# A change to a kernel

A Trainium2 kernel in raw Bass. Each change is traced through the code before it is run; then its result is given, and at the end why.

## The inputs

From the reference program:

~~~python
D_MODEL = 1024
BATCH = 1
SEQ = 256
DEPTH = 2
DEC_BATCH = 1
DEC_SEQ = 1024
PAST_LEN = 512
GRID_W = 64
HEAD_DIM = 64
NA_HEADS = 4
NA_KH = 8
NA_KW = 16
DIFF_HEADS = 4
DIFF_QK_DIM = 32
DIFF_V_DIM = 2 * DIFF_QK_DIM
FNET_GROUPS = 4
FNET_GROUP_DIM = 64
SWA_HEADS = 4
SWA_KV_HEADS = 2
SWA_WINDOW = 128
D_FF = 4 * D_MODEL
Q_BLOCK = 128
ROPE_BASE = 10000.0
NORM_EPS = 1e-6
NEG_INF = -1e30
NA_WIDTH = NA_HEADS * HEAD_DIM
DIFF_QK_WIDTH = DIFF_HEADS * 2 * DIFF_QK_DIM
DIFF_WIDTH = DIFF_HEADS * DIFF_V_DIM
FNET_WIDTH = FNET_GROUPS * FNET_GROUP_DIM
SWA_WIDTH = SWA_HEADS * HEAD_DIM
SWA_KV_WIDTH = SWA_KV_HEADS * HEAD_DIM
MIX_WIDTH = NA_WIDTH + DIFF_WIDTH + FNET_WIDTH + SWA_WIDTH
IN_WIDTH = 3 * NA_WIDTH + 2 * DIFF_QK_WIDTH + DIFF_WIDTH + FNET_WIDTH + SWA_WIDTH + 2 * SWA_KV_WIDTH
kernel_name = 'hybrid_diffusion_prefix_trunk_step'
~~~

The reference program's inputs, by name, type and shape:

~~~text
x_prompt: float32 [1, 256, 1024]
x_sample: float32 [1, 1024, 1024]
cache_na_k: float32 [1, 2, 512, 4, 64]
cache_na_v: float32 [1, 2, 512, 4, 64]
cache_diff_k: float32 [1, 2, 512, 4, 64]
cache_diff_v: float32 [1, 2, 512, 4, 64]
cache_swa_k: float32 [1, 2, 512, 2, 64]
cache_swa_v: float32 [1, 2, 512, 2, 64]
c: float32 [1, 1024]
c_ctx: float32 [1024]
w_ada: float32 [2, 1024, 6144]
b_ada: float32 [2, 6144]
norm1_g: float32 [2, 1024]
norm2_g: float32 [2, 1024]
w_in: float32 [2, 1024, 2304]
na_rpb: float32 [2, 4, 15, 31]
diff_lq1: float32 [2, 32]
diff_lk1: float32 [2, 32]
diff_lq2: float32 [2, 32]
diff_lk2: float32 [2, 32]
diff_subln_g: float32 [2, 64]
w_fourier: float32 [2, 256, 256]
swa_sink: float32 [2, 4]
w_out: float32 [2, 1024, 1024]
w_mlp1: float32 [2, 1024, 4096]
w_mlp2: float32 [2, 4096, 1024]
final_g: float32 [1024]
~~~

## The kernel

This version passes the check below. Parts that the changes do not touch are left out, as marked.

~~~python
import math
from collections import namedtuple
from contextlib import ExitStack
import numpy as np
import concourse.bass as bass
from concourse import mybir
F32 = mybir.dt.float32
F32R = mybir.dt.float32r
ALU = mybir.AluOpType
ACT = mybir.ActivationFunctionType
AX = mybir.AxisListType
P = 128
D = 1024
KT = D // P
SEQ, LAT, PAST, DEPTH = 256, 1024, 512, 2
HALF = LAT // 2
TOK = LAT + SEQ
KEYS = LAT + PAST + SEQ
GRID_W, NA_KH, NA_KW = 64, 8, 16
ROWS = LAT // GRID_W
HD = 64
# ... lines 22 to 26 left out
CHUNKS = [(0, 512), (512, 512), (1024, 256)]
NCH = len(CHUNKS)
UW = 256
FS = float(32) ** -0.5
QS = float(HD) ** -0.5
# ... lines 32 to 38 stand in the diff
NADA, NADA1 = 12, 4
def constants():
    c = {}
    eye = np.eye(P, dtype=np.float32)
    i = np.arange(P)
    c["ident"] = eye
# ... lines 45 to 50 left out
    a = 2.0 * np.pi * (np.outer(np.arange(SEQ), np.arange(SEQ)) % SEQ) / SEQ
    c["dft_ctx"] = np.stack([np.cos(a), np.sin(a)]).astype(np.float32) / np.float32(math.sqrt(SEQ * HD))
    a = 2.0 * np.pi * (np.outer(np.arange(HALF), np.arange(HALF + 1)) % LAT) / LAT
# ... lines 54 to 56 left out
    fold = fold.astype(np.float32) / np.float32(math.sqrt(LAT * HD))
# ... lines 58 to 61 left out
    rope = np.zeros((2, 2, P, LAT), np.float32)
    t = np.arange(LAT)
    for kind, d in enumerate((32, HD)):
# ... lines 65 to 67 left out
        for r in range(P):
# ... lines 69 to 71 left out
            rope[kind, 0, r] = np.cos(a)
            rope[kind, 1, r] = np.sin(a) * (-1.0 if j % n < half else 1.0)
    c["rope"] = rope
# ... lines 75 to 97 left out
def attention_jobs():
    jobs, v = [], 0
    for kind, heads in (("B", [(h, s) for h in range(4) for s in range(2)]), ("A", [(h, 0) for h in range(4)]),
                        ("D", [(h, 0) for h in range(4)])):
        for h, s in heads:
            for c in range(NCH):
                jobs.append((kind, h, s, c, v))
            v += 1
    return jobs
def row_pieces(kind, c):
    out = []
    if c == 2:
        return [(t, 0, LAT + PAST, SEQ, None) for t in range(2)]
    for t in range(4):
        tt = 4 * c + t
        if kind == "B":
            out += [(t, s, 512 * s, 512, None) for s in range(3)]
        elif kind == "A":
            k0, n = (0 if tt < 2 else LAT // 2, 256) if at_edge(tt) else ((tt - 2) * P, 320)
            out += [(t, s, k0 + n * s, n, table_col(tt, k0 // GRID_W, False) + n * s) for s in range(2)]
            out += [(t, 2, LAT, PAST, None)]
        else:
            lo, hi = max(tt - 1, 0), min(tt + 1, LAT // P - 1)
            out += [(t, 0, lo * P, (hi - lo + 1) * P, (lo - tt + 1) * P), (t, 1, LAT, PAST, None)]
    return out
def key_steps(kind, c):
    if c == 2:
        return [(LAT + PAST + P * k, 0, SEQ, None) for k in range(2)]
    out = [(LAT + P * k, 0, 512, None) for k in range(PAST // P)]
    for kt in range(LAT // P):
        if kind == "B":
            out.append((kt * P, 0, 512, None))
            continue
        if kind == "A":
            ts = [t for t in range(4) if (kt // 4 == c if at_edge(4 * c + t) else abs(4 * c + t - kt) <= 2)]
        else:
            ts = [t for t in range(4) if abs(4 * c + t - kt) <= 1]
        if ts:
            q0, n = ts[0] * P, len(ts) * P
            tab = kt if kind == "A" else (4 * c + ts[0] - kt + 1) * P
            out.append((kt * P, q0, n, tab))
    return out
def bias_segments(c, kt, q0, n):
    ts = range(4 * c + q0 // P, 4 * c + (q0 + n) // P)
    runs = [[t for t in ts if at_edge(t) == e] for e in (True, False)]
    return [((r[0] - ts[0]) * P, len(r) * P, table_col(r[0], 2 * kt, True)) for r in runs if r]
# ... lines 144 to 149 left out
PIECES = sum(n_pieces(j) for j in range(NJ))
STEPS = sum(n_steps(j) for j in range(NJ))
PIECE0 = [sum(n_pieces(i) for i in range(j)) for j in range(NJ + 1)]
STEP0 = [sum(n_steps(i) for i in range(j)) for j in range(NJ + 1)]
# ... lines 154 to 178 left out
MAXIMA_AT = [piece_slot(PIECE0[j + 1] - 1) for j in range(NJ)]
ROW_AT = [-1 if MAXIMA_AT[j] < 0 and j == 0 else max(MAXIMA_AT[j] + 1, STEP0[j] - ROW_LEAD) for j in range(NJ)]
assert all(ROW_AT[j] < STEP0[j] for j in range(NJ)) and sorted(ROW_AT) == ROW_AT
TAKE_AT = [STEP0[j + 1] + LAG for j in range(NJ)]
def in_groups():
# ... lines 184 to 209 stand in the diff
GROUPS = in_groups()
# ... lines 211 to 229 stand in the diff
        _x["hi"] = _h
# ... lines 231 to 246 stand in the diff
              for w in range(2)]
STRIPS = [[(8, 49, 0, 1, NA_KW), (0, 8, 0, 0, NA_KW), (57, 7, 48, 0, NA_KW)],
          [(7, 49, 0, 1, NA_KW), (0, 7, 1, 1, 8), (56, 8, 49, 1, 8), (0, 16, 0, 0, 8), (48, 16, 56, 0, 8)]]
def check_strips():
    col = np.arange(GRID_W)
    cstart = np.clip(col - NA_KW // 2, 0, GRID_W - NA_KW)
    cmask = (col[None, :] >= cstart[:, None]) & (col[None, :] < cstart[:, None] + NA_KW)
# ... lines 254 to 263 left out
ADD0 = [sum(1 for a in ADDS if a[0] < j) for j in range(NJ + 1)]
HEAD_DMAS = [7 if JOBS[v * NCH][0] == "B" else 4 for v in range(16)]
HEAD_IN = [16 * sum(HEAD_DMAS[u] for u in range(v + 1) if u % 2 == v % 2) for v in range(16)]
HEAD_ALL = [HEAD_IN[14], HEAD_IN[15]]
REST_DMAS = [(0 if JOBS[v * NCH][0] == "B" else 2) + (3 if JOBS[v * NCH][2] == 0 else 0) for v in range(16)]
REST_IN = [16 * sum(REST_DMAS[u] for u in range(v + 1) if u % 2 == v % 2) for v in range(16)]
REST_ALL = [REST_IN[14], REST_IN[15]]
FIRST_D = [j[0] for j in JOBS].index("D")
PAIRS = [v for v in range(NV) if JOBS[v * NCH][0] != "B" and JOBS[v * NCH][1] % 2 == 1]
# ... lines 273 to 276 left out
D_JOBS = [j for j in range(NJ) if JOBS[j][0] == "D"]
T_USES = [sum(1 for i in range(NT) if i % 2 == b) for b in range(2)]
N_USES = [sum(1 for i in range(NN) if i % 2 == b) for b in range(2)]
R_USES = [sum(1 for i in range(NR) if i % 2 == b) for b in range(2)]
# ... lines 281 to 288 left out
NX = 6 * D // NB
# ... lines 290 to 292 left out
CACHE_AT = [g["i"] for g in GROUPS if g["form"] == "cache"]
U_GROUPS = [[g["i"] for g in GROUPS if g["unit"] == u] for u in range(NU_IN)]
LOAD_AT = [{U_GROUPS[u][0]: u + 2 for u in range(NU_IN - 2)} for _ in range(DEPTH)]
LO_AT = [{U_GROUPS[u][3]: u + 2 for u in range(NU_IN - 2)} for _ in range(DEPTH)]
for _t, _u, _at in ((LOAD_AT, 3, 10), (LOAD_AT, 4, U_GROUPS[2][2]), (LO_AT, 2, 9), (LO_AT, 3, U_GROUPS[2][1]),
                    (LO_AT, 4, U_GROUPS[2][7])):
    for _l in range(DEPTH):
        _t[_l] = {i: u for i, u in _t[_l].items() if u != _u}
        _t[_l][_at] = _u
ADA_AT = {U_GROUPS[0][0] + n - 4: n for n in range(NADA1, NADA)}
Temps = namedtuple("Temps", "sq xr std rstd total")
def trunk(nc, I, O):
    ctx = ExitStack()
    ctx.enter_context(nc.allow_non_contiguous_dma(reason="small vectors are laid over the partitions"))
    def sem(name):
        return ctx.enter_context(nc.semaphore(name))
# ... lines 309 to 319 left out
    def put(name, shape, dt=F32):
        ap, cur["c"] = at(name, shape, dt, cur["c"])
        cur["c"] = -(-cur["c"] // 32) * 32
        return ap
# ... lines 324 to 327 left out
    for s in range(3):
        a, o = at(f"w_hi{s}", [P, 2048], F32R, W0 + s * 16384)
        b, _ = at(f"w_lo{s}", [P, 2048], F32R, o)
        w_hi.append(a)
        w_lo.append(b)
    stage, _ = at("stage", [P, 2048], F32, W0 + 3 * 16384)
    ident = put("ident", [P, P])
# ... lines 335 to 362 left out
    temps = [Temps(sq, xr, std, rstd, [sq_sum]), Temps(sq, xr, std, rstd, fin_sum)]
    t16 = [at(f"border{i}", [P, 512], F32, W0 + 2048 * i)[0] for i in range(8)]
    temps.append(Temps(t16[0:2], t16[2:4], t16[4], t16[5:7], [t16[7], rstd[1]]))
    zf = [put(f"zf{i}", [P, 512]) for i in range(2)]
    z_hi = [put(f"z_hi{i}", [P, 512], F32R) for i in range(2)]
# ... lines 368 to 373 stand in the diff
    rp2 = [put(f"rp2{i}", [P, 512]) for i in range(2)]
    zr = [put("zr0", [P, 512])]
    assert cur["c"] <= TMP2
    tmp()
    nx_w = put("nx_w", [P, KT, NX])
# ... lines 379 to 388 left out
    w_hi.append(a)
    w_lo.append(b)
    ada_w = []
    off = H0
    for s in range(4):
        a, off = at(f"ada_w{s}", [P, KT, 512], F32, off)
        ada_w.append(a)
    m_row, _ = at("m_row", [P, 4, 512], F32, TMP2 + 16384)
    ada_h = [at(f"ada_h{i}", [P, KT // 2, 512], F32, W0 + 32768 + 8192 * i)[0] for i in range(2)]
    x_nat, off = at("x_nat", [P, TOK // P, D], F32, W0)
# ... lines 399 to 402 left out
    dft_x, off = at("dft_x", [P, 2, SEQ // P, SEQ], F32, off)
    g_cs, off = at("g_cs", [P, 2, 2, 256], F32, off)
    fc_e, off = at("fc_e", [P, FKT, 256], F32, off)
    fc_x, off = at("fc_x", [P, SEQ // P, 256], F32, off)
# ... lines 407 to 414 left out
    for s in range(2):
        for lst, nm, shp, dt in ((q1, "q1", [P, TOK], F32R), (q2, "q2", [96, TOK], F32R), (k1, "k1", [P, KEYS], F32R),
                                 (k2, "k2", [96, KEYS], F32R), (vv, "vv", [P, KEYS // P, P], F32)):
            a, off = at(f"{nm}_{s}", shp, dt, off)
            lst.append(a)
    NP_RING = 5
    prob = []
    for s in range(NP_RING):
        a, off = at(f"prob{s}", [P, 512], F32, off)
        prob.append(a)
# ... lines 425 to 429 left out
    for s in range(2):
        for lst, nm in ((na_q, "na_q"), (na_k, "na_k")):
            a, off = at(f"{nm}{s}", [P, TABLE], F32, off)
            lst.append(a)
# ... lines 434 to 437 left out
    for s in range(2):
        a, off = at(f"sb{s}", [P, 512], F32, off)
        sb.append(a)
# ... lines 441 to 461 left out
    y_nat, _ = at("y_nat", [P, TOK // P, D], F32, W0)
    bank = ctx.enter_context(nc.psum_tensor("bank", [P, 8, 512], F32))
    def scratch(name, shape):
        return nc.dram_tensor(name, shape, F32).ap()
    s_q = {k: scratch(f"s_q{k}", [2, 256, TOK]) for k in "ABD"}
    s_k = {k: scratch(f"s_k{k}", [2, 256 if k != "D" else P, KEYS]) for k in "ABD"}
    s_v = scratch("s_v", [TOK, 1024])
    s_o = scratch("s_o", [2, D, TOK])
# ... lines 470 to 487 left out
    n_acc = sem("n_acc")
    n_sq, n_squ, n_std, n_rs, n_t, n_hi, n_lo = (sem("n_sq"), sem("n_squ"), sem("n_std"), sem("n_rs"), sem("n_t"),
                                                 sem("n_hi"), sem("n_lo"))
    z_full = sem("z_full")
    zf_rdy, rp_full, rp_1, rp_2, zr_rdy, zhi_rdy, zlo_rdy = (sem("zf_rdy"), sem("rp_full"), sem("rp_1"), sem("rp_2"),
# ... lines 493 to 498 stand in the diff
    f_in = sem("f_in")
    f_flip, f_fold = sem("f_flip"), sem("f_fold")
    f_gp, f_g, f_full, f_ev, f_o, f_hi, f_lo = (sem("f_gp"), sem("f_g"), sem("f_full"), sem("f_ev"), sem("f_o"), sem("f_hi"),
                                                sem("f_lo"))
# ... lines 503 to 525 left out
    def settle(e):
        e.sem_inc(seen, 1)
    def barrier(e, k):
        settle(e)
        e.drain().then_inc(phase, 1)
        e.wait_ge(phase, 5 * k)
        settle(e)
    SLOT_OUT = [2, 3, 0, 1]
    def unit_slot(n, l=0):
        if n < NU_IN:
            return (n + l) % 3
        if n < NU_IN + NU_OUT:
            return SLOT_OUT[n - NU_IN]
        b, down = divmod(n - NU_IN - NU_OUT, 2)
        return 2 if down else b % 2
    def unit_prev(n):
        if n < NU_IN:
            return max(n - 3, 1) if n >= 3 else None
        if n < NU_IN + NU_OUT + 3:
            return None
        return n - 2 if (n - NU_IN - NU_OUT) % 2 else n - 4
    def hi_unit(pool, l, n, slot, prev):
# ... lines 548 to 550 left out
        settle(pool)
# ... lines 552 to 555 left out
    def load_unit(sp, l, n, src):
        sp.wait_ge(wlo_rdy, l * U_LAYER + n + 1)
        sp.dma_start(stage.rearrange("p (k n) -> p k n", k=src.shape[1]), src).then_inc(stage_full, 16)
# ... lines 559 to 577 left out
        c0, n = CHUNKS[c]
# ... lines 579 to 581 left out
    def square_apart(act, nn, c, x, k):
        c0, n = CHUNKS[c]
# ... lines 584 to 586 left out
        elif acc0(nn, c) + max(x - 2, 0):
# ... lines 588 to 603 left out
    def root(act, nn, c):
# ... lines 605 to 607 left out
        act.activation(temps_of(nn).std[:, :n], bank[:, sum_bank(nn, c), :n], ACT.Sqrt, bias=eps_c, scale=1.0 / D
                       ).then_inc(n_std, 1)
    def upper_norm(act, nn, c, k):
        c0, n = CHUNKS[c]
# ... lines 612 to 630 left out
        c0, n = CHUNKS[c]
# ... lines 632 to 642 left out
        c0, n = CHUNKS[c]
# ... lines 644 to 660 left out
    def _(sp):
        for dst, src in ((ident, I["k_ident"]), (cond[:, :, 0], I["c"].rearrange("b (k p) -> p (b k)", p=P)),
                         (cond[:, :, 1], I["c_ctx"].rearrange("(k p) -> p k", p=P)), (ones, I["k_ones"][:, 0:P]),
                         (pair, I["k_pair"])):
            sp.dma_start(dst, src).then_inc(const_in, 16)
        for t in range(TOK // P):
            src = I["x_sample"][0, t * P:(t + 1) * P] if t < LAT // P else I["x_prompt"][0, t * P - LAT:(t + 1) * P - LAT]
            sp.dma_start(x_nat[:, t], src).then_inc(xin[t // 4], 16)
# ... lines 669 to 683 left out
        for dst, src in ((headsum, I["k_headsum"]), (swap, I["k_swap"].rearrange("s p n -> p s n")),
                         (fin_a[:, :, 0], I["final_g"].rearrange("(k p) -> p k", p=P))):
            sp.dma_start(dst, src).then_inc(late_in, 16)
        sp.dma_start(s_ones, I["k_ones"][0:1, :]).then_inc(ones_in, 16)
        for l in range(DEPTH):
# ... lines 689 to 692 left out
            for i, nm in enumerate(("diff_lq1", "diff_lk1", "diff_lq2", "diff_lk2")):
                sp.dma_start(lam_v[:, i], bass.AP(tensor=I[nm].tensor, offset=l * 32, ap=[[0, P], [1, 32]])
# ... lines 695 to 700 left out
            load_unit(sp, l, 0, w_in_v[l, :, :, 0:UW])
            if l == 0:
                sp.wait_ge(xt_full, FT)
                sp.wait_ge(cond_d, 3)
                load_ada_half(NADA1, 0)
                load_ada_half(NADA1, 1)
# ... lines 707 to 712 stand in the diff
                    what, kind, row = g["dst"]
                    dst = (s_q if what == "q" else s_k)[kind]
                    for part, src in ((0, z_hi[s]), (1, z_lo[s])):
                        sp.dma_start(dst[part, row:row + P, g["col"]:g["col"] + g["n"]],
                                     src[:, :g["n"]].bitcast(F32)).then_inc(z_out[s], 16)
# ... lines 718 to 737 stand in the diff
                    if x or l:
                        sp.wait_ge(z_full, l * NG + (CACHE_AT[x - 1] if x else 0) + 1)
                    b = GROUPS[CACHE_AT[x]]
                    sp.dma_start(cache_n, cache_src[b["kind"]][0, l].rearrange("(t p) h d -> p t (h d)", p=P)[
                        :, :, b["row"]:b["row"] + P]).then_inc(cache_in, 16)
                if g["i"] in LOAD_AT[l]:
                    u = LOAD_AT[l][g["i"]]
                    load_unit(sp, l, u, w_in_v[l, :, :, u * UW:(u + 1) * UW])
                if l == 0 and ADA_AT.get(g["i"], 0) > NADA1:
                    load_ada_half(ADA_AT[g["i"]], 0)
                    load_ada_half(ADA_AT[g["i"]], 1)
                if g["form"] == "rope":
                    r = g["ri"]
                    if r == 0:
                        sp.wait_ge(n_lo, l * (2 * NCH * KT) + (NCH * KT + CREDIT))
                        if l:
                            settle(sp)
                            sp.wait_ge(nx_mods, 4)
                    sp.wait_ge(rp_1, l * NR + r + 1)
                    sp.wait_ge(rp_2, l * NR + r + 1)
                    kd = 0 if g["kind"] == "B" else 1
                    sp.dma_start(rope_t[r % 2], I["k_rope"][kd, :, :, g["c"] * 512:(g["c"] + 1) * 512].rearrange(
                        "s p n -> p s n")).then_inc(rope_in[r % 2], 16)
                if g["i"] >= 1:
                    store(GROUPS[g["i"] - 1])
            store(GROUPS[-1])
            if l == 0:
                sp.wait_ge(ones_in, 16)
            for s in range(2):
# ... lines 767 to 772 stand in the diff
                sp.dma_start(fc_n, fc[0:HALF].rearrange("(t p) n -> p t n", p=P)).then_inc(f_in, 16)
                sp.dma_start(fc_r[:, 0:FKT - 1], fc[HALF + 1:LAT + 1 - P].rearrange("(t p) n -> p t n", p=P)).then_inc(f_in, 16)
                sp.dma_start(fc_r[0:P - 1, FKT - 1], fc[LAT + 1 - P:LAT]).then_inc(f_in, 16)
                sp.dma_start(fc_r[P - 1:P, FKT - 1], fc[0:1]).then_inc(f_in, 16)
                sp.dma_start(flip, I["k_flip"]).then_inc(f_in, 16)
                sp.dma_start(fc_h, fc[HALF:HALF + 1]).then_inc(f_in, 16)
                sp.dma_start(fc_x, fc[LAT:TOK].rearrange("(t p) n -> p t n", p=P)).then_inc(f_in, 16)
# ... lines 780 to 785 left out
            def load_head(v):
# ... lines 787 to 790 left out
                S = head_in[b]
                if kind == "B":
                    r0 = h * 64 + half * 32
                    parts_q = [(0, 0), (32, 1), (64, 0)]
                    parts_k = [(0, 0), (32, 0), (64, 1)]
                    for (row, part), (rk, pk) in zip(parts_q, parts_k):
                        sp.dma_start(q1[b][row:row + 32].bitcast(F32), s_q["B"][part, r0:r0 + 32]).then_inc(S, 16)
                        sp.dma_start(k1[b][rk:rk + 32].bitcast(F32), s_k["B"][pk, r0:r0 + 32]).then_inc(S, 16)
                    sp.dma_start(k1[b][96:97].bitcast(F32), ones_row(KEYS)).then_inc(S, 16)
                else:
                    r0 = h * 64
                    rk = h * 64 if kind == "A" else (h // 2) * 64
                    for part in range(2):
                        sp.dma_start(q1[b][part * 64:part * 64 + 64].bitcast(F32), s_q[kind][part, r0:r0 + 64]
                                     ).then_inc(S, 16)
                        sp.dma_start(k1[b][part * 64:part * 64 + 64].bitcast(F32), s_k[kind][0, rk:rk + 64]
                                     ).then_inc(S, 16)
                    sp.dma_start(q2[b][0:64].bitcast(F32), s_q[kind][0, r0:r0 + 64]).then_inc(rest_in[b], 16)
                    sp.dma_start(k2[b][0:64].bitcast(F32), s_k[kind][1, rk:rk + 64]).then_inc(rest_in[b], 16)
            def load_values(v):
                kind, h, half, _, _ = JOBS[v * NCH]
                S, vb = rest_in[v % 2], h % 2
                if half == 0:
                    if h >= 2 or kind != "B":
                        sp.wait_ge(pv_done, l * STEPS + STEP0[(v - 1) * NCH])
                    c0 = {"A": h * 64, "B": 256 + h * 64, "D": 896 + (h // 2) * 64}[kind]
                    cache = {"A": I["cache_na_v"], "B": I["cache_diff_v"], "D": I["cache_swa_v"]}[kind]
                    hk = h // 2 if kind == "D" else h
                    vs = slice(vb * 64, vb * 64 + 64)
                    sp.dma_start(vv[vb][:, 0:8, vs], s_v[0:LAT, c0:c0 + 64].rearrange("(t p) d -> p t d", p=P)
                                 ).then_inc(S, 16)
                    sp.dma_start(vv[vb][:, 8:12, vs], cache[0, l, :, hk].rearrange("(t p) d -> p t d", p=P)
                                 ).then_inc(S, 16)
                    sp.dma_start(vv[vb][:, 12:14, vs], s_v[LAT:TOK, c0:c0 + 64].rearrange("(t p) d -> p t d", p=P)
                                 ).then_inc(S, 16)
# ... lines 826 to 849 left out
            def store_out(kind, h2, c):
# ... lines 851 to 853 left out
                r0 = {"A": 0, "B": 256, "D": 768}[kind] + h2 * P
                sp.wait_ge(ao_l, l * NAO + i + 1)
                for part, src in ((0, ao_hi[s]), (1, ao_lo[s])):
                    sp.dma_start(s_o[part, r0:r0 + P, c0:c0 + n], src[:, :n].bitcast(F32)).then_inc(ao_out[s], 16)
# ... lines 858 to 863 left out
            for v in range(NV):
# ... lines 865 to 867 left out
                if kind == "A" and 1 <= h < 3:
                    sp.wait_ge(s1_max, l * PIECES + PIECE0[v * NCH])
                    settle(sp)
# ... lines 871 to 878 left out
                if v == 1:
                    sp.wait_ge(toe_in, (l + 1) * TOE_DMAS * 16)
                    sp.wait_ge(b_init, l * 4 + 4)
                    settle(sp)
# ... lines 883 to 888 left out
                if v * NCH == FIRST_D:
                    sp.wait_ge(s1_max, l * PIECES + PIECE0[FIRST_D])
                    settle(sp)
                    sp.wait_ge(s2_add, l * NADD + ADD0[FIRST_D])
                    settle(sp)
                if kind == "D" and h < 2:
# ... lines 895 to 900 left out
            store_out("B", 0, 0)
# ... lines 902 to 942 left out
        for t in range(TOK // P):
            sp.wait_ge(y_ev, y_ev_at(t))
            dst = O["y_sample"][0, t * P:(t + 1) * P] if t < LAT // P else O["y_prompt"][0, t * P - LAT:(t + 1) * P - LAT]
            sp.dma_start(dst, y_nat[:, t]).then_inc(y_out, 16)
# ... lines 947 to 949 left out
    def _(pool):
        pool.sem_inc(mhi_rdy, CREDIT)
        pool.sem_inc(rp_2, CREDIT)
        for l in range(DEPTH):
# ... lines 954 to 957 left out
            def turned(g):
                r = g["ri"]
                pool.wait_ge(zf_rdy, l * NR + r + 1)
                pool.wait_ge(rope_in[r % 2], l * R_USES[r % 2] * 16 + (r // 2 + 1) * 16)
                pool.wait_ge(zr_rdy, l * NR + r + 1)
                pool.tensor_tensor(rp2[r % 2], zf[r % 2], rope_t[r % 2][:, 0], ALU.mult).then_inc(rp_2, 1)
            for g in GROUPS:
                if g["i"] and GROUPS[g["i"] - 1]["form"] == "rope":
                    turned(GROUPS[g["i"] - 1])
                if g.get("first_of_unit") and g["unit"] + 2 < NU_IN:
# ... lines 968 to 970 left out
                    elif u == 2:
# ... lines 972 to 976 left out
            def scale(v):
# ... lines 978 to 981 left out
                if kind != "B":
                    done = sum(1 for p in PAIRS if p < v) * NCH
# ... lines 984 to 986 left out
                    settle(pool)
                    pool.tensor_tensor(o_ad[o], raw, rden[o], ALU.mult).then_inc(o_mul, 1)
                elif half == 0:
                    pool.tensor_tensor(o_b[o, h // 2], raw, rden[o], ALU.mult).then_inc(o_mul, 1)
                else:
                    pool.wait_ge(o_mul, l * NV + v)
                    settle(pool)
# ... lines 994 to 996 left out
            for v in range(NV):
                scale(v)
            pool.wait_ge(sn_o, l * 6 + 6)
            pool.wait_ge(ao_l, (l + 1) * NAO)
            for u in range(NU_OUT):
                if u == 1:
                    for s in range(NCH):
                        pool.wait_ge(ao_out[s], (l + 1) * (NAO // NCH) * 32)
                        settle(pool)
                if u == 2:
                    pool.wait_ge(f_o, (l + 1) * NCH * 2)
                n = NU_IN + u
# ... lines 1009 to 1013 left out
            n = NU_IN + NU_OUT
# ... lines 1015 to 1020 left out
            def hidden(b, bb, c):
                n_ = CHUNKS[c][1]
                for m in range(2):
# ... lines 1024 to 1027 left out
                    settle(pool)
                    pool.tensor_scalar(m_hi[buf][:, m, :n_], m_f[m][:, :n_], 1.0, 0.0, ALU.mult, ALU.add
                                       ).then_inc(mhi_rdy, 1)
            def block_(b, bb, last):
                for c in range(NCH):
                    hidden(b, bb, c)
                    if c == 0 and not last:
                        u = NU_IN + NU_OUT + b * 2 + 2
# ... lines 1036 to 1038 left out
                if not last:
                    u = NU_IN + NU_OUT + b * 2 + 3
# ... lines 1041 to 1060 left out
    def _(act):
# ... lines 1062 to 1065 left out
        act.activation(cond_t[:, 0], cond, ACT.Exp, scale=-1.0).then_inc(cond_e, 1)
        def expand(l, h, r, strip):
            row = BR * GRID_W
            o, n, i, st, w = strip
            src = bass.AP(tensor=(I["na_rpb"] if r == 0 else I["na_rpb_rev"]).tensor,
                          offset=(l * 4 + h) * BR * BC + (i - o) + NA_KW - 1, ap=[[BC, BR], [st - 1, n], [1, w]])
            dst = bass.AP(tensor=s_toe.tensor, offset=((l * 4 + h) * 2 + r) * GRID_W * row + o * row + i,
                          ap=[[GRID_W, BR], [row + st, n], [1, w]])
            act.dma_start(dst, src).then_inc(toe_in, 16)
        def copy_rows(n):
# ... lines 1076 to 1080 left out
            act.activation(m_row[0:98, n % 4], bank[0:98, 2 + n % 2 if n < NADA1 else 7, :], ACT.Copy).then_inc(ada_copied, 1)
# ... lines 1082 to 1092 left out
        for l in range(DEPTH):
            def upper(g, src):
                s = g["hi"] % 2
                if g["hi"] >= 2:
                    act.wait_ge(z_out[s], l * T_USES[s] * 32 + (g["hi"] // 2) * 32)
                act.activation(z_hi[s][:, :g["n"]], src[:, :g["n"]], ACT.Copy, scale=g.get("scale", 1.0)
                               if g["form"] != "rope" else 1.0).then_inc(zhi_rdy, 1)
# ... lines 1100 to 1105 stand in the diff
                    r = g["ri"]
# ... lines 1107 to 1113 stand in the diff
                    act.activation(vn[s], src[:, :UW], ACT.Copy).then_inc(vn_rdy, 1)
                if g["i"] and GROUPS[g["i"] - 1]["form"] == "rope":
                    p = GROUPS[g["i"] - 1]
                    act.wait_ge(zr_rdy, l * NR + p["ri"] + 1 + CREDIT)
                    upper(p, zr[0])
            if l == 0:
                root(act, 0, 2)
                for k in range(KT):
                    upper_norm(act, 0, 0, k)
            for k in range(KT):
                upper_norm(act, l * 2, 1, k)
            for g in GROUPS:
# ... lines 1126 to 1150 left out
            def max_row(j):
                kind, _, _, c, v = JOBS[j]
                c0, n = CHUNKS[c]
                r, dst = (96, q1[v % 2]) if kind == "B" else (64, q2[v % 2])
                act.wait_ge(m_rowp, l * NJ + j + 1)
                act.activation(dst[r:r + 1, c0:c0 + n], bank[r:r + 1, 7, :n], ACT.Copy, scale=-1.0).then_inc(m_rdy, 1)
            def exponentials(j, i):
# ... lines 1158 to 1162 left out
                if tab is None:
                    act.wait_ge(s2_full, l * STEPS + si + 1)
                    src = bank[:, 2 + si % 3, :n]
                else:
                    a = ADD_INDEX[(j, i)]
                    act.wait_ge(s2_add, l * NADD + a + 1)
                    src = sb[a % 2][:, :n]
                act.activation(prob[si % NP_RING][:, :n], src, ACT.Exp, scale=FS if kind == "B" else 1.0
# ... lines 1171 to 1180 left out
            def upper_out(idx, src, n):
# ... lines 1182 to 1184 left out
                act.activation(ao_hi[s][:, :n], src, ACT.Copy).then_inc(ao_h, 1)
# ... lines 1186 to 1189 left out
            def take(j):
# ... lines 1191 to 1195 left out
                act.activation(o_raw[v % 2][:, c0:c0 + n], bank[:, 5 + j % 2, :n], ACT.Copy).then_inc(o_free, 1)
            max_row(0)
            for s in range(STEPS + LAG + 1):
# ... lines 1199 to 1203 left out
                if s < STEPS and i == 0 and JOBS[j][0] == "D":
# ... lines 1205 to 1214 left out
            for x in range(2 * NCH):
                n = CHUNKS[x // 2][1]
                act.wait_ge(sn_full, l * 6 + x + 1)
                act.activation(sn_t[x][:, :n], bank[:, x % 2, :n], ACT.Sqrt, bias=eps_c, scale=1.0 / HD).then_inc(sn_std, 1)
            def transformed(x):
                act.wait_ge(f_full, l * 7 + x + 1)
                act.activation(f_ab[x][:, 0:HALF], bank[:, 2 + x], ACT.Copy).then_inc(f_ev, 1)
# ... lines 1222 to 1225 left out
            def upper_fourier(c):
                c0, n = CHUNKS[c]
                for m in range(2):
                    act.wait_ge(f_o, (l * NCH + c) * 2 + m + 1)
                    act.activation(h_hi[:, 4 + m, c0:c0 + n], bank[:, (0 if c == 1 else 6) + m, :n], ACT.Copy).then_inc(f_hi, 1)
# ... lines 1231 to 1234 left out
            for m in range(2):
                act.wait_ge(f_full, l * 7 + 4 + m + 1)
                act.activation(f_col[:, m:m + 1], bank[:, m, 0:1], ACT.Copy).then_inc(f_ev, 1)
# ... lines 1238 to 1242 left out
            for x in range(4):
                act.wait_ge(f_full, l * 7 + 7)
                act.activation(f_ab[x][:, HALF:HALF + SEQ], bank[:, 2 + x, :SEQ], ACT.Copy).then_inc(f_ev, 1)
# ... lines 1246 to 1276 left out
            def row(i):
# ... lines 1278 to 1280 left out
                act.activation(y_nat[:, 4 * c:4 * c + n // P, k * P:(k + 1) * P],
                               bank[:, i % 4, :n].rearrange("p (t f) -> p t f", f=P), ACT.Copy).then_inc(y_ev, 1)
# ... lines 1283 to 1305 left out
    def _(dve):
# ... lines 1307 to 1321 left out
        dve.tensor_copy(ident_r, ident).then_inc(identr_rdy, 1)
# ... lines 1323 to 1338 left out
        for l in range(DEPTH):
# ... lines 1340 to 1370 left out
            def lower(g, src, scale):
                s = g["hi"] % 2
                n = g["n"]
                dve.wait_ge(zhi_rdy, l * NT + g["hi"] + 1)
                dve.scalar_tensor_tensor(out=z_lo[s][:, :n], in0=src[:, :n], scalar=scale, in1=z_hi[s][:, :n].bitcast(F32),
                                         op0=ALU.mult, op1=ALU.subtract).then_inc(zlo_rdy, 1)
            def evacuate(g):
                if g["form"] in ("t", "cache"):
                    lower(g, bank[:, g["i"] % 4], g.get("scale", 1.0))
                if g["i"] and GROUPS[g["i"] - 1]["form"] == "rope":
                    p = GROUPS[g["i"] - 1]
                    r = p["ri"]
                    dve.wait_ge(rp_full, l * NR + r + 1 + CREDIT)
                    dve.wait_ge(rope_in[r % 2], l * R_USES[r % 2] * 16 + (r // 2 + 1) * 16)
                    dve.tensor_tensor(rp1, bank[:, 4 + r % 2], rope_t[r % 2][:, 1], ALU.mult).then_inc(rp_1, 1)
                    dve.wait_ge(rp_1, l * NR + r + 1 + CREDIT)
                    dve.wait_ge(rp_2, l * NR + r + 1 + CREDIT)
# ... lines 1388 to 1435 left out
            def piece(j, p):
# ... lines 1437 to 1446 left out
                src = bank[:, gi % 2, :n]
                if tab is None:
                    dve.tensor_reduce(mp[j % 2][:, t, x:x + 1], src, AX.X, ALU.max).then_inc(s1_max, 1)
# ... lines 1450 to 1596 left out
            def block_(b, bb, last):
# ... lines 1598 to 1604 left out
                if not last:
                    lo_unit(dve, l, NU_IN + NU_OUT + b * 2 + 2, (bb + 1) % 2)
# ... lines 1607 to 1611 left out
                if not last:
                    lo_unit(dve, l, NU_IN + NU_OUT + b * 2 + 3, 2)
# ... lines 1614 to 1663 left out
    def _(pe):
# ... lines 1665 to 1669 left out
        for i in range(FT):
# ... lines 1671 to 1676 left out
            for t in range(nt):
                mm = pe.transpose(bank[:, 4 + i % 2, t * P:(t + 1) * P], x_nat[:, 4 * c + t, k * P:(k + 1) * P], ident)
# ... lines 1679 to 1688 left out
        def columns(n):
            pe.wait_ge(ada_copied, n + 1)
            for j in range(4):
                x = (n * 4 + j) * 2
                mm = pe.matmul(bank[:, 1 if n < NADA1 else 6, x:x + 2], m_row[0:BIAS_ROW + 1, n % 4, j * P:(j + 1) * P],
                               pair[0:BIAS_ROW + 1], start=True, stop=True)
            mm.then_inc(ada_cols, 1)
        for n in range(NADA1):
# ... lines 1697 to 1702 left out
            if n:
                columns(n - 1)
        columns(NADA1 - 1)
        def ada_late(n):
            if n > NADA1:
                columns(n - 1)
# ... lines 1709 to 1719 left out
        for l in range(DEPTH):
            def in_group(g):
                i = g["i"]
                if i >= 4:
                    p = GROUPS[i - 4]
                    if p["form"] == "rope":
# ... lines 1726 to 1738 stand in the diff
                if g.get("first_of_unit"):
                    pe.wait_ge(wlo_rdy, l * U_LAYER + u + 1 + 1)
                s = unit_slot(u, l)
                for k in range(KT):
                    if g["form"] == "n":
                        t = slice(g["t"] * P, (g["t"] + 1) * P)
                        w = slice(k * UW, (k + 1) * UW)
                        x, mm = three(out, h_hi[:, k, t], h_lo[:, k, t], w_hi[s][:, w], w_lo[s][:, w], k == 0, k == KT - 1)
                    else:
                        w = slice(k * UW + g["m"] * P, k * UW + (g["m"] + 1) * P)
# ... lines 1749 to 1751 left out
                    if k == 0 and g.get("first_of_unit"):
                        x.then_inc(w_used, 1)
                mm.then_inc(z_full, 1)
            def swapped(g):
                r = g["ri"]
                pe.wait_ge(zf_rdy, l * NR + r + 1)
                pe.wait_ge(rp_1, l * NR + r + 1)
                pe.matmul(bank[:, 4 + r % 2], swap[:, 0 if g["kind"] == "B" else 1], zf[r % 2], start=True, stop=True
# ... lines 1760 to 1770 left out
            for g in GROUPS:
                if l == 0 and g["i"] - 2 in ADA_AT:
                    ada_late(ADA_AT[g["i"] - 2])
                if l == 0 and g["i"] == U_GROUPS[2][0]:
                    columns(NADA - 1)
                if g["unit"] == 0 and g["m"] == 0:
# ... lines 1777 to 1784 left out
                if GROUPS[g["i"] - 1]["form"] == "rope":
                    swapped(GROUPS[g["i"] - 1])
# ... lines 1787 to 1789 left out
            def piece(j, p):
# ... lines 1791 to 1798 left out
                rows = 96 if kind == "B" else P
# ... lines 1800 to 1810 left out
            def scores(j, i):
# ... lines 1812 to 1823 left out
                if kind == "B":
# ... lines 1825 to 1829 left out
            def values(j, i):
# ... lines 1831 to 1837 left out
                if i == 0 and kind == "D":
                    d = sum(1 for x in JOBS[:j] if x[0] == "D")
# ... lines 1840 to 1843 left out
                pe.matmul(ob[:, q0:q0 + n], vv[h % 2][:, key0 // P], prob[si % NP_RING][:, :n],
                          start=(i == 0 and kind != "D"), stop=(i == len(steps) - 1)).then_inc(pv_done, 1)
# ... lines 1846 to 1915 left out
            for m2 in range(2):
                mixed(bank[:, 6 + m2, :SEQ], m2, lambda x: f_ab[x][:, HALF:HALF + SEQ], True).then_inc(f_o, 1)
            for q, (c, u, m) in enumerate(OUT_GROUPS):
                c0, n = CHUNKS[c]
                s = unit_slot(NU_IN + u)
                if c == 0 and m == 0:
                    pe.wait_ge(wlo_rdy, l * U_LAYER + NU_IN + u + 1 + 1)
# ... lines 1923 to 1947 left out
            def block_(b, bb):
                def up(c):
                    c0, n = CHUNKS[c]
                    s = bb
                    if c == 0:
                        pe.wait_ge(wlo_rdy, l * U_LAYER + b * 2 + (NU_IN + NU_OUT + 1 + 1))
# ... lines 1954 to 1965 left out
                def down(c):
                    n = CHUNKS[c][1]
                    buf = (bb * 3 + c) % 2
                    if c == 0:
                        pe.wait_ge(wlo_rdy, l * U_LAYER + b * 2 + (NU_IN + NU_OUT + 2 + 1))
# ... lines 1971 to 2009 left out
_OUTS = [("y_prompt", (1, SEQ, D)), ("y_sample", (1, LAT, D)), ("o_na_k", (1, DEPTH, SEQ, 4, HD)),
         ("o_na_v", (1, DEPTH, SEQ, 4, HD)), ("o_df_k", (1, DEPTH, SEQ, 4, HD)), ("o_df_v", (1, DEPTH, SEQ, 4, HD)),
         ("o_sw_k", (1, DEPTH, SEQ, 2, HD)), ("o_sw_v", (1, DEPTH, SEQ, 2, HD))]
def kernel(**inputs):
# ... lines 2014 to 2019 left out
    I = {n: nc.dram_tensor("in_" + n, a.shape, F32, kind="ExternalInput").ap() for n, a in arrays.items()}
    O = {n: nc.dram_tensor("out_" + n, shape, F32, kind="ExternalOutput").ap() for n, shape in _OUTS}
# ... lines 2022 to 2024 left out
~~~

## The check

Each version is built for the chip and then run in the instruction-level simulator with its race detector on. The run must end, and the outputs must be finite and agree with the reference within bounds. A version can fail by a data race, a semaphore race, a deadlock, NaN or inf, wrong values, a read of memory that it has not written, or a refusal by the build. The simulator fills memory that was never written with NaN and refuses most reads of bytes that still belong to an earlier tile.

## Change 1, to the kernel above

~~~diff
--- before.py
+++ after.py
@@ -32,7 +32,7 @@
 NU_IN, NU_OUT, NB = W_IN // UW, D // UW, D_FF // UW
 U_LAYER = NU_IN + NU_OUT + 2 * NB
 IN_UNITS = [("t", "A", "q"), ("t", "A", "k"), ("n", "na_v", 0), ("t", "B", "q"), ("t", "B", "k"), ("n", "df_v", 256),
-            ("n", "fc", 512), ("t", "D", "q"), ("s", "D", "k")]
+            ("n", "fc", 512), ("t", "D", "q"), ("t", "D", "kv")]
 BR, BC = 2 * NA_KH - 1, 2 * NA_KW - 1
 CREDIT = 2
 BIAS_ROW = 100
@@ -184,26 +184,43 @@
     gs = []
     caches = [dict(form="cache", kind=kind, row=rows, unit=-1, col=LAT, n=PAST, dst=("k", kind, rows))
               for kind, rows in (("A", 0), ("A", 128), ("B", 0), ("B", 128), ("D", 0))]
-    def columns(u, c):
+    def column(u, c, m):
         form, kind, what = IN_UNITS[u]
         c0, n = CHUNKS[c]
-        for m in range(2 if form == "t" else 1):
-            rope = kind in "BD" and c < 2
-            col = c0 if what == "q" or c < 2 else LAT + PAST
-            gs.append(dict(form="rope" if rope else "t", unit=u, m=m, c=c, n=n, col=col, kind=kind,
-                           scale=QS if (what == "q" and kind != "B") else 1.0, dst=(what, kind, m * P)))
+        g = dict(unit=u, m=m, c=c, n=n)
+        if what == "kv" and m:
+            gs.append(dict(form="v", turn=0, **g))
+            return
+        keys = what != "q"
+        rope = kind in "BD" and c < 2
+        if keys and c == 2:
+            g["turn"] = m * n
+        gs.append(dict(form="rope" if rope else "t", col=LAT + PAST if keys and c == 2 else c0, kind=kind,
+                       scale=QS if (what == "q" and kind != "B") else 1.0, dst=(what[0], kind, m * P), **g))
+    def turned(u, c):
+        gs.append(dict(form="x", unit=u, c=c, n=512))
     for c in range(NCH):
         for u in range(2):
-            columns(u, c)
+            for m in range(2):
+                column(u, c, m)
     for u, (form, kind, what) in enumerate(IN_UNITS):
-        if form in "ts" and u > 1:
+        if form == "t" and 1 < u < NU_IN - 1:
             for c in range(NCH):
-                columns(u, c)
-        if form in "ns" or (form == "t" and what == "k"):
+                for m in range(2):
+                    column(u, c, m)
+        if u == NU_IN - 1:
+            for c in range(2):
+                column(u, c, 1)
+                column(u, c, 0)
+                turned(u, c)
+            column(u, 2, 0)
+            column(u, 2, 1)
+            gs[-1]["turn"] = SEQ
+        if u == NU_IN - 1 or what == "k":
+            turned(u, 2)
+        if form == "n":
             for t in range(TOK // P):
-                if form == "t" and t < LAT // P:
-                    continue
-                gs.append(dict(form="n", unit=u, t=t, n=UW, nform=form))
+                gs.append(dict(form="n", unit=u, t=t, n=UW))
         if 2 <= u < 2 + len(caches):
             gs.append(caches[u - 2])
     return gs
@@ -211,19 +228,27 @@
 for _u in range(NU_IN):
     [g for g in GROUPS if g["unit"] == _u][-1]["last_of_unit"] = True
     [g for g in GROUPS if g["unit"] == _u][0]["first_of_unit"] = True
-_t = _r = _n = 0
+_t = _r = _n = _v = _x = 0
 for _i, _g in enumerate(GROUPS):
     _g["i"] = _i
+    if "turn" in _g:
+        _g["xi"] = _x
+        _g["vi"] = _v
+        _v += 1
     if _g["form"] == "n":
         _g["ni"] = _n
         _n += 1
-    else:
+    elif _g["form"] == "x":
+        _g["xi"] = _x
+        _g["vi"] = _v - 1
+        _x += 1
+    elif _g["form"] != "v":
         _g["ti"] = _t
         _t += 1
     if _g["form"] == "rope":
         _g["ri"] = _r
         _r += 1
-NG, NT, NR, NN = len(GROUPS), _t, _r, _n
+NG, NT, NR, NN, NTURN, NX_IN = len(GROUPS), _t, _r, _n, _v, _x
 _h = 0
 for _i, _g in enumerate(GROUPS):
     for _x in ([_g] if _g["form"] in ("t", "cache") else []) + ([GROUPS[_i - 1]] if _i and GROUPS[_i - 1]["form"] == "rope" else []):
@@ -231,16 +256,18 @@
         _h += 1
 assert _h == NT and GROUPS[-1]["form"] != "rope"
 def n_stores(g):
-    n = 1 if g["nform"] != "t" else 0
-    if g["t"] >= LAT // P:
-        n += 2 if g["nform"] == "s" else (g["unit"] in (1, 2, 4, 5))
-    return n
+    return 1 + (g["t"] >= LAT // P and g["unit"] in (2, 5))
+def n_turned(g):
+    return (3 if g["c"] == 2 else 1) if g["unit"] == NU_IN - 1 else 1
 _b = [0, 0]
 for _g in GROUPS:
     if _g["form"] == "n":
         _g["stored_before"] = _b[_g["ni"] % 2]
         _b[_g["ni"] % 2] += 16 * n_stores(_g)
 N_BYTES = _b
+X_GROUPS = [_g for _g in GROUPS if _g["form"] == "x"]
+X_OUT = [16 * sum(n_turned(g) for g in X_GROUPS[:x + 1] if g["xi"] % 2 == x % 2) for x in range(NX_IN)]
+X_ALL = [max(X_OUT[x] for x in range(NX_IN) if x % 2 == s) for s in range(2)]
 FKT = HALF // P
 F_DMAS = 14
 BIAS_PARTS = [[(a, 0, 1 - a, FULL_ROWS) for a in range(2)] + [(a, INNER0 + (a + w) * GRID_W, 3 + w, NA_KH) for a in range(2)]
@@ -368,6 +395,8 @@
     z_lo = [put(f"z_lo{i}", [P, 512], F32R) for i in range(2)]
     vn = [put(f"vn{i}", [P, UW]) for i in range(2)]
     cache_n = put("cache_n", [P, 4, P])
+    zv = [put(f"zv{i}", [P, 512]) for i in range(2)]
+    xn = [put(f"xn{i}", [P, 512]) for i in range(2)]
     tmp()
     rope_t = [put(f"rope_t{i}", [P, 2, 512]) for i in range(2)]
     rp1 = put("rp1", [P, 512])
@@ -493,6 +522,7 @@
                                                              sem("zr_rdy"), sem("zhi_rdy"), sem("zlo_rdy"))
     z_out = [sem(f"z_out{i}") for i in range(2)]
     vn_rdy = sem("vn_rdy")
+    zv_rdy, xn_rdy, xn_out = sem("zv_rdy"), sem("xn_rdy"), [sem(f"xn_out{i}") for i in range(2)]
     vn_out = [sem(f"vn_out{i}") for i in range(2)]
     rope_in = [sem(f"rope_in{i}") for i in range(2)]
     cache_in = sem("cache_in")
@@ -707,6 +737,25 @@
             load_unit(sp, l, 1, w_in_v[l, :, :, UW:2 * UW])
             cache_src = {"A": I["cache_na_k"], "B": I["cache_diff_k"], "D": I["cache_swa_k"]}
             def store(g):
+                if g["form"] == "v":
+                    return
+                if g["form"] == "x":
+                    x = g["xi"]
+                    S = xn_out[x % 2]
+                    src = xn[x % 2].rearrange("p (t f) -> p t f", t=4 if g["c"] < 2 else 2)
+                    sp.wait_ge(xn_rdy, l * NX_IN + x + 1)
+                    c0, n = CHUNKS[g["c"]]
+                    if g["unit"] == NU_IN - 1:
+                        sp.dma_start(s_v[c0:c0 + n, 896:1024].rearrange("(t p) f -> p t f", p=P),
+                                     src if g["c"] < 2 else src[:, :, P:UW]).then_inc(S, 16)
+                        if g["c"] == 2:
+                            for nm, f in (("o_sw_k", 0), ("o_sw_v", P)):
+                                sp.dma_start(O[nm][0, l].rearrange("(t p) h d -> p t (h d)", p=P), src[:, :, f:f + P]
+                                             ).then_inc(S, 16)
+                    else:
+                        sp.dma_start(O["o_na_k" if g["unit"] == 1 else "o_df_k"][0, l].rearrange(
+                            "(t p) h d -> p t (h d)", p=P), src).then_inc(S, 16)
+                    return
                 if g["form"] != "n":
                     s = g["hi"] % 2
                     sp.wait_ge(zlo_rdy, l * NT + g["hi"] + 1)
@@ -718,20 +767,12 @@
                     return
                 s = g["ni"] % 2
                 sp.wait_ge(vn_rdy, l * NN + g["ni"] + 1)
-                t, form = g["t"], g["nform"]
-                if form != "t":
-                    c0 = 768 if form == "s" else IN_UNITS[g["unit"]][2]
-                    sp.dma_start(s_v[t * P:(t + 1) * P, c0:c0 + UW], vn[s]).then_inc(vn_out[s], 16)
-                name = {1: "o_na_k", 2: "o_na_v", 4: "o_df_k", 5: "o_df_v"}.get(g["unit"])
-                if t >= LAT // P:
+                t, c0 = g["t"], IN_UNITS[g["unit"]][2]
+                sp.dma_start(s_v[t * P:(t + 1) * P, c0:c0 + UW], vn[s]).then_inc(vn_out[s], 16)
+                name = {2: "o_na_v", 5: "o_df_v"}.get(g["unit"])
+                if t >= LAT // P and name:
                     r0 = t * P - LAT
-                    if name:
-                        sp.dma_start(O[name][0, l, r0:r0 + P].rearrange("t h d -> t (h d)"), vn[s]).then_inc(vn_out[s], 16)
-                    if form == "s":
-                        sp.dma_start(O["o_sw_k"][0, l, r0:r0 + P].rearrange("t h d -> t (h d)"), vn[s][:, 0:P]
-                                     ).then_inc(vn_out[s], 16)
-                        sp.dma_start(O["o_sw_v"][0, l, r0:r0 + P].rearrange("t h d -> t (h d)"), vn[s][:, P:UW]
-                                     ).then_inc(vn_out[s], 16)
+                    sp.dma_start(O[name][0, l, r0:r0 + P].rearrange("t h d -> t (h d)"), vn[s]).then_inc(vn_out[s], 16)
             for g in GROUPS:
                 if g["i"] == U_GROUPS[1][5] or g["i"] - 2 in CACHE_AT[:-1]:
                     x = CACHE_AT.index(g["i"] - 2) + 1 if g["i"] - 2 in CACHE_AT else 0
@@ -767,6 +808,8 @@
                 sp.wait_ge(z_out[s], (l + 1) * T_USES[s] * 32)
                 settle(sp)
                 sp.wait_ge(vn_out[s], (l + 1) * N_BYTES[s])
+                settle(sp)
+                sp.wait_ge(xn_out[s], (l + 1) * X_ALL[s])
             barrier(sp, l * PHASES + 1)
             def load_fourier():
                 fc = s_v[:, 512:768]
@@ -1100,6 +1143,9 @@
             def evacuate(g):
                 act.wait_ge(z_full, l * NG + g["i"] + 1)
                 src = bank[:, g["i"] % 4]
+                if "turn" in g:
+                    act.activation(zv[g["xi"] % 2][:, g["turn"]:g["turn"] + g["n"]], src[:, :g["n"]], ACT.Copy
+                                   ).then_inc(zv_rdy, 1)
                 if g["form"] in ("t", "cache"):
                     upper(g, src)
                 elif g["form"] == "rope":
@@ -1107,7 +1153,12 @@
                     act.wait_ge(rp_full, l * NR + r + 1)
                     act.wait_ge(rp_2, l * NR + r + 1)
                     act.activation(zf[r % 2], src, ACT.Copy, scale=g["scale"]).then_inc(zf_rdy, 1)
-                else:
+                elif g["form"] == "x":
+                    x = g["xi"]
+                    if x >= 2:
+                        act.wait_ge(xn_out[x % 2], l * X_ALL[x % 2] + X_OUT[x - 2])
+                    act.activation(xn[x % 2], src, ACT.Copy).then_inc(xn_rdy, 1)
+                elif g["form"] == "n":
                     s = g["ni"] % 2
                     if g["ni"] >= 2:
                         act.wait_ge(vn_out[s], l * N_BYTES[s] + g["stored_before"])
@@ -1726,13 +1777,26 @@
                         pe.wait_ge(zf_rdy, l * NR + p["ri"] + 1)
                     elif p["form"] == "n":
                         pe.wait_ge(vn_rdy, l * NN + p["ni"] + 1)
-                    else:
+                    elif p["form"] == "x":
+                        pe.wait_ge(xn_rdy, l * NX_IN + p["xi"] + 1)
+                    elif p["form"] != "v":
                         pe.wait_ge(zlo_rdy, l * NT + p["hi"] + 1)
+                    if "turn" in p:
+                        settle(pe)
+                        pe.wait_ge(zv_rdy, l * NTURN + p["vi"] + 1)
                 out = bank[:, i % 4, :g["n"]]
                 if g["form"] == "cache":
                     pe.wait_ge(cache_in, l * 80 + (CACHE_AT.index(i) + 1) * 16)
                     for t in range(4):
                         mm = pe.transpose(out[:, t * P:(t + 1) * P], cache_n[:, t], ident)
+                    mm.then_inc(z_full, 1)
+                    return
+                if g["form"] == "x":
+                    pe.wait_ge(zv_rdy, l * NTURN + g["vi"] + 1)
+                    z = zv[g["xi"] % 2]
+                    for x in range(4):
+                        o = x if g["c"] < 2 else x % 2 * 2 + x // 2
+                        mm = pe.transpose(out[:, o * P:(o + 1) * P], z[:, x * P:(x + 1) * P], ident)
                     mm.then_inc(z_full, 1)
                     return
                 u = g["unit"]
~~~

### Trace

1. Hunks in order.
- `IN_UNITS`: unit 8 changes from ("s","D","k") to ("t","D","kv").
- `in_groups`: the transposed "n" groups go. New forms are "v" (value columns) and "x" (turn on the PE), with key `turn`.
- Numbering adds `xi`, `vi`, `NTURN`, `NX_IN`. `n_stores` shrinks, and `n_turned`, `X_OUT`, `X_ALL` are new.
- SBUF adds `zv` and `xn`, two [P,512] F32 buffers each. Semaphores add `zv_rdy`, `xn_rdy`, `xn_out[2]`.
- SP `store` gains "v" and "x" cases, and loses the "s" and key stores from `vn`. Before barrier 1 it waits on `xn_out`.
- ACT copies PSUM to `zv`, and turned banks to `xn`. PE gains bank-release waits and the turning transposes.

2. Group list by hand. The c loop gives i=0..11 (units 0, 1); i=10 and 11 are unit 1, c=2, with turn 0 and 256. Then x at 12; unit 2 at 13..22; cache 23; unit 3 at 24..29; cache 30; unit 4 at 31..36 (35, 36 turned); x at 37; cache 38; unit 5 at 39..48; cache 49; unit 6 at 50..59; cache 60; unit 7 at 61..66. Unit 8 is v 67, rope 68, x 69, v 70, rope 71, x 72, t 73, v 74, x 75. So NG=76 and the last form is "x", which satisfies `GROUPS[-1]["form"] != "rope"`.

3. Does `_h == NT` hold? NT counts t, rope and cache: 6+6+6+6+6+3+5 = 38. Each rope is followed by another group, so every one receives a `hi`; x at 69 hands one to rope 68. NR is 4+4+4+2 = 14. The assert holds.

4. Turn indices. vi 0,1 at 10,11; 2,3 at 35,36; 4 at 67; 5 at 70; 6,7 at 73,74. The x groups take `_v - 1`: 1, 3, 4, 5, 7. The turns carry xi 0,0,1,1,2,3,4,4, equal to the xi of the x that follows, so writer and reader choose the same `zv[xi % 2]`. The reuse of `_x` in the later `hi` loop comes after `NX_IN` is taken.

5. Is `zv` fully written before it is read? At c<2 the v copy covers 0:512. At c=2 the halves are 0:256 and 256:512, since `gs[-1]["turn"] = SEQ` overrides the 0. PE waits `zv_rdy >= l*8 + vi + 1`, which counts every earlier ACT copy. All columns are covered.

6. Can ACT overwrite `zv[0]` under a transpose? xi=4 writes at group 73 after `z_full >= 74`; the reader was group 69, whose last transpose raised `z_full` to 70. The Trainium skill states in its PSUM and TensorE pages that matmuls complete in program order, so the count implies the read ended. xi=2 at group 67 against reader 12 is further apart, and layer 1's group 10 follows group 75 of layer 0 in the same count.

7. Data layout. "t" output is [channel, token]. For c<2 block x becomes tokens of block x by 128 value channels, stored with t=4 to rows c0..c0+511, columns 896:1024. The attention reads 896 + (h//2)*64, so that agrees. Columns 768:896 lose their writer, and the printed readers (0, 256, 512:768, 896) never touch them.
For c=2, o = x%2*2 + x//2 sends x=0,1,2,3 to 0,2,1,3: each token block holds m0 then m1. With t=2, f=256, keys are 0:128 and values 128:256, matching `src[:, :, P:UW]` and the o_sw stores. For units 1 and 4 the 256 columns are heads 0..3 in order. The copy has no scale, which suits raw context keys; c=2 has no rope.

8. `xn` reuse. n_turned is 1,1,1,1,3, so X_OUT = 16,16,32,32,80 and X_ALL = [80,32]. xi=2 waits 16 on parity 0, xi=3 waits 16 on parity 1, xi=4 waits 32. Could a later DMA fill an earlier count? Each parity's next store needs the new `xn_rdy`, which ACT raises only after that wait, so stores of different turns never overlap; the three of xi=4 are awaited together at 80. Layer 1's xi 0 and 1 have no wait, but SP waits both totals before barrier 1 of layer 0. The DMA rule that only the full 16 proves landing is met.

9. Bank release. Group i waits GROUPS[i-4]. For v 67 at i=71: `zv_rdy` 5. For t 10 at i=14: `zlo_rdy` and `zv_rdy`. For x 69 at i=73: `xn_rdy`. Does ACT's extra read collide with DVE's read of the same bank? `lower` waits `zhi_rdy`, raised by `upper` after the `zv` copy on the same ACT queue, strict FIFO by the skill; the instructions both read through ACT, then DVE. No overlap there.

10. Cycles? PE at 69 needs evacuation of 67, which needs only `z_full` 68. ACT at 69 copies `xn`, then waits for rope 68's `zr_rdy`; PE issues `swapped(68)` around group 69 without waiting on ACT's later work. ACT at 75 needs store(69), issued by SP at g=70; store(68) at g=69 needs `zlo_rdy` of rope 68, produced during evacuation of 69. Rope 71 (r=13) waits `rp_1 >= 14`, and two of those are credits, so r=11 suffices. No cycle among the printed waits.

11. Weights and caches. `LOAD_AT`, `LO_AT`, `CACHE_AT` are derived: unit 3 load stays at 10, unit 3 low half at 14, unit 4 load at 15. Unit 8 first is v 67, which reaches the `wlo_rdy` wait, since only cache and x return early. The last group of unit 1 is x 12; the bodies that release its weights are partly left out. Cache 0 loads at g=11; cache 1 at g=25 waits `z_full` 24. Fine.

12. `n_stores`: units 2 and 5 at t>=8 give 2, else 1; `store` issues exactly these, with `name` absent for unit 6. N_BYTES agrees.

13. Legality. Transposes read SBUF F32 with `ident`, as F32 into PSUM; ACT reads PSUM and writes SBUF; DMAs touch only SBUF and DRAM. All permitted.

14. Space: `zv` and `xn` add 8192 bytes per partition before `tmp()`. The limit and what `tmp()` does are in left-out lines, so no total can be formed and no fault can be shown. After the phase, `xn` is drained by SP's waits and `zv` by the barrier's drain.

15. Weighing: no fault was found in counts, layout, ordering or progress. The riskiest access is the `zv` rewrite at group 73, closed by `act.wait_ge(z_full, l * NG + g["i"] + 1)`. What remains is unprinted placement of the 8 KiB, either a refusal or an overlay. The forecast is a pass.

Verdict before the run: it passes the check (chance of passing: 82 in 100).

### Result

The version passed the check. It also gave the right result on a Trainium2 chip.

## Why change 1 passed

A near version failed with a data race:

~~~text
PsumBankConflict: PSUM bank conflict (core 0): DVE READ(bank) and the earlier Activation READ(bank) both use PSUM bank 2, partitions 0-31, and nothing orders them: the earlier instruction is Activation instruction #82 and engine DVE is only synchronized with Activation instructions through #81.
Prior Instruction I-3761 : ACT Activation out=[dt.float32@zv0_105_set:[[512, 128], [1, 256]]] in=[dt.float32@bank_set+1024:[[4096, 128], [1, 256]], 0, 1, 0] func=ActivationFunctionType.Copy  update:S[zv_rdy]++1
[cut]
~~~

From that version to this one:

~~~diff
--- before.py
+++ after.py
@@ -1144,4 +1144,7 @@
                 act.wait_ge(z_full, l * NG + g["i"] + 1)
                 src = bank[:, g["i"] % 4]
+                if "turn" in g:
+                    act.activation(zv[g["xi"] % 2][:, g["turn"]:g["turn"] + g["n"]], src[:, :g["n"]], ACT.Copy
+                                   ).then_inc(zv_rdy, 1)
                 if g["form"] in ("t", "cache"):
                     upper(g, src)
@@ -1161,7 +1164,4 @@
                         act.wait_ge(vn_out[s], l * N_BYTES[s] + g["stored_before"])
                     act.activation(vn[s], src[:, :UW], ACT.Copy).then_inc(vn_rdy, 1)
-                if "turn" in g:
-                    act.activation(zv[g["xi"] % 2][:, g["turn"]:g["turn"] + g["n"]], src[:, :g["n"]], ACT.Copy
-                                   ).then_inc(zv_rdy, 1)
                 if g["i"] and GROUPS[g["i"] - 1]["form"] == "rope":
                     p = GROUPS[g["i"] - 1]
~~~

The weakest place is a turned "t" group, where one PSUM bank has three reads: ACT's copy to `zv`, ACT's `upper` and DVE's `lower`. DVE is held by one line, `dve.wait_ge(zhi_rdy, l * NT + g["hi"] + 1)`, and `upper` raises that semaphore. Here the `if "turn" in g:` copy stands before `upper(g, src)`. ACT's queue is strict FIFO by the skill's PSUM page, so `zhi_rdy` also covers the copy.

The near version put the copy after `upper`, so `zhi_rdy` could release `lower` while ACT still read the bank. The message fits: the copy is Activation instruction #82, DVE is synchronized only through #81 (likely that group's `upper`), and the bank is 2. Its output, 256 columns at the start of `zv0`, fits group 10: 10 % 4 = 2, `turn` 0. The DVE read is likely that group's `lower`; the message does not print it.

The rule comes from both the message and the PSUM page: reads by two engines of one bank and quadrant also collide. On a chip the page reports error 1004 and wrong read data; no chip run of the near version is shown.

PE's reuse of the bank is held separately, by its wait on `zlo_rdy` and by `pe.wait_ge(zv_rdy, l * NTURN + p["vi"] + 1)`.

The trace in hindsight. The forecast was right. Step 9 decided it: it asked whether ACT's extra read collides with DVE's read of the same bank, and closed it by `zhi_rdy` being raised "after the `zv` copy on the same ACT queue". That is the order the near version lacked. 76 groups, NT 38, NR 14, the `zv_rdy` values, X_OUT 16, 16, 32, 32, 80 and X_ALL 80, 32 all recount.

Step 15 ranked the `zv` rewrite at group 73 as riskiest; the near run points to step 9's bank instead. Step 14 left the placement of 8192 bytes open, and the pass settles that this build accepts it. Steps 10 and 11 rested partly on left-out lines: where `in_group` is called relative to the printed `swapped` call, the `rp_1` credits and the weight release.

To carry over. When a change adds a second read of a PSUM bank on one engine, check that it is issued before that engine's compute instruction (not a nop, semaphore increment or DMA) whose semaphore releases another engine onto that bank, or that the other engine is otherwise held until the new read is complete too; two reads also collide.
